# A change to a kernel

A Trainium2 kernel in raw Bass for eight cores. Each change is traced through the code before it is run; then its result is given, and at the end why.

## The inputs

From the reference program:

~~~python
D_MODEL = 1024
BATCH = 8
SEQ = 2048
DEPTH = 1
DEC_BATCH = 128
DEC_SEQ = 8
PAST_LEN = 16384
CONV_W = 4
LRU_WIDTH = D_MODEL
LRU_BLOCKS = 8
LRU_BLOCK = LRU_WIDTH // LRU_BLOCKS
LRU_C = 8.0
GDN_HEADS = 8
GDN_DK = 128
GDN_DV = 128
GDN_KEY_W = GDN_HEADS * GDN_DK
GDN_VAL_W = GDN_HEADS * GDN_DV
GDN_QKV_W = 2 * GDN_KEY_W + GDN_VAL_W
GDN_CHUNK = 64
NORM_EPS = 1e-6
IN_SPLITS = (LRU_WIDTH, LRU_WIDTH, GDN_QKV_W, GDN_VAL_W, GDN_HEADS, GDN_HEADS, D_MODEL, D_MODEL)
IN_WIDTH = sum(IN_SPLITS)
def setup_inputs(seed: int = 0) -> dict:
    key = jax.random.key(seed)
    ks = jax.random.split(key, 24)
    f32 = jnp.float32
    nrm = lambda k, shape, s: jax.random.normal(k, shape, f32) * s
    a_u = jax.random.uniform(ks[14], (DEPTH, LRU_WIDTH), f32, 0.9, 0.999)
    dt = jnp.exp(jax.random.uniform(ks[17], (DEPTH, GDN_HEADS), f32, np.log(0.001), np.log(0.1)))
    return {
        "x_prompt": nrm(ks[0], (BATCH, SEQ, D_MODEL), 1.0),
        "x_sample": nrm(ks[1], (DEC_BATCH, DEC_SEQ, D_MODEL), 1.0),
        "state_lru_conv": nrm(ks[2], (DEPTH, DEC_BATCH, CONV_W - 1, LRU_WIDTH), 1.0),
        "state_lru_h": nrm(ks[3], (DEPTH, DEC_BATCH, LRU_WIDTH), 0.5),
        "state_gdn_conv": nrm(ks[4], (DEPTH, DEC_BATCH, CONV_W - 1, GDN_QKV_W), 1.0),
        "state_gdn_S": nrm(ks[5], (DEPTH, DEC_BATCH, GDN_HEADS, GDN_DK, GDN_DV), 0.1),
        "norm_pre": 1.0 + nrm(ks[6], (DEPTH, D_MODEL), 0.05),
        "norm_post": 1.0 + nrm(ks[7], (DEPTH, D_MODEL), 0.05),
        "w_in": nrm(ks[8], (DEPTH, D_MODEL, IN_WIDTH), D_MODEL ** -0.5),
        "lru_conv_w": nrm(ks[9], (DEPTH, CONV_W, LRU_WIDTH), CONV_W ** -0.5),
        "lru_conv_b": nrm(ks[10], (DEPTH, LRU_WIDTH), 0.02),
        "lru_wa": nrm(ks[11], (DEPTH, LRU_BLOCKS, LRU_BLOCK, LRU_BLOCK), LRU_BLOCK ** -0.5),
        "lru_ba": nrm(ks[12], (DEPTH, LRU_WIDTH), 0.02),
        "lru_wx": nrm(ks[13], (DEPTH, LRU_BLOCKS, LRU_BLOCK, LRU_BLOCK), LRU_BLOCK ** -0.5),
        "lru_bx": nrm(ks[15], (DEPTH, LRU_WIDTH), 0.02),
        "lru_a_logit": jnp.log(a_u) - jnp.log1p(-a_u),
        "gdn_conv_w": nrm(ks[16], (DEPTH, CONV_W, GDN_QKV_W), CONV_W ** -0.5),
        "gdn_A_log": jnp.log(jax.random.uniform(ks[18], (DEPTH, GDN_HEADS), f32, 1.0, 16.0)),
        "gdn_dt_bias": dt + jnp.log(-jnp.expm1(-dt)),
        "gdn_norm_w": 1.0 + nrm(ks[19], (DEPTH, GDN_DV), 0.05),
        "w_br_lru": nrm(ks[20], (DEPTH, LRU_WIDTH, D_MODEL), LRU_WIDTH ** -0.5),
        "w_br_gdn": nrm(ks[21], (DEPTH, GDN_VAL_W, D_MODEL), GDN_VAL_W ** -0.5),
        "w_out": nrm(ks[22], (DEPTH, D_MODEL, D_MODEL), D_MODEL ** -0.5),
    }
~~~

## The kernel

This version passes the check below. Parts that the changes do not touch are left out, as marked.

~~~python
import numpy as np
import concourse.bass as bass
import concourse.mybir as mybir
from concourse.bass_utils import run_bass_kernel_spmd
from contextlib import ExitStack
F32 = mybir.dt.float32
BF16 = mybir.dt.bfloat16
F32R = mybir.dt.float32r
AF = mybir.ActivationFunctionType
ALU = mybir.AluOpType
NCORES = 8
D = 1024
KC = 8
# ... lines 14 to 25 left out
    def up(self, ins, by=1):
        ins.then_inc(self.sem, by)
        self.n += by
        return self.n
# ... lines 30 to 39 left out
def gdn_order():
    when = []
    def put(t, *task):
        when.append((t, len(when), task))
    starts, burst = [], []
    tp = tc = th = 0.0
    ends = [(0.0, 0.0)] * 3
    for k in range(20):
        full = k % 5 < 4
# ... lines 49 to 55 stand in the diff
        tp += 8 * gap
        tc = starts[-1][1] + 1.2 * (len(half) - 1) + 2.4 * (2 * levels(k) + 1 if full else 7)
        th += 36.0
        ends.append((tc, th))
    def next_burst(t):
        return min([b for b in burst if b > t] + [t + 100.0]) if t < burst[-1] else t
    for k in range(20):
        s = k % 5
        full = s < 4
        gap = 4.5 if full else 2.5
        tp, tc, th = starts[k]
        for n, (hh, j) in enumerate(((0, 1), (1, 1), (0, 0), (1, 0), (0, 2), (1, 2), (0, 3), (1, 3))):
            t = tp + n * gap
            put(t, "proj", k, hh, j)
            if j < 3:
                put(t - 1.0, "zin", k, hh, j)
# ... lines 72 to 83 stand in the diff
                put(t + 1.9, "wld", k // 5 + 1, hh, j)
        t = burst[k] - 1.1
        half = (0, 1) if full else (0,)
        put(tp, "rows", k)
        put(t + 0.1, "ssum", k)
        for x in half:
            put(t + 0.2 + 1.2 * x, "dec", k, x)
            put(t + 1.1 + 1.5 * x, "dexp", k, x)
        put(t + 1.2, "rs", k)
        put(t + 3.4, "lam", k)
        for x in half:
            put(t + 4.0 + 2.5 * x, "lms", k, x)
        e = 2.4
        for x in half:
            t = tc + 1.2 * x
            put(t, "tr", k, x)
            put(t + 0.5, "ktc", k, x)
            put(t + 0.5, "vrc", k, x)
            put(t + 1.2, "kgd", k, x)
# ... lines 103 to 123 left out
        if full:
            for c in range(4):
# ... lines 126 to 131 left out
                put(t + 0.6, "qc", k, x, cc)
                put(t + 1.4, "co", k, x, cc)
                put(t + 1.9, "ce", k, x, cc)
                put(t + 2.7, "s16c", k, x, cc)
                if cc == 1:
                    put(t + 3.4, "os", k, x)
                    put(t + 6.0, "orr", k, x)
                    t = next_burst(t + 6.5) + 0.7
                    put(t, "ors", k, x)
                    put(t + 2.2, "on", k, x)
                    put(t + 3.2, "ont", k, x)
                    put(t + 3.8, "go", k, x)
        else:
            for hh in range(2):
                t = th + 20.0 * hh
                put(tc if hh == 0 else t - 7.0, "sq", k, hh)
                put(t, "s1", k, hh)
                put(t + 1.6, "s1c", k, hh)
# ... lines 150 to 155 left out
                    put(t + 2.5 + 2.0 * q4, "km", k, hh, q4)
                    put(t + 4.6 + 2.0 * q4, "s4", k, hh, q4)
                    put(t + 5.2 + 2.0 * q4, "s5", k, hh, q4)
            t = th + 20.0 + 4.5
            put(t, "os", k, 0)
            put(t + 2.5, "orr", k, 0)
            t = next_burst(t + 3.0) + 0.7
            put(t, "ors", k, 0)
            put(t + 2.2, "on", k, 0)
            put(t + 3.2, "ont", k, 0)
            put(t + 3.8, "go", k, 0)
    return [task for t, i, task in sorted(when)]
class K:
    def __init__(self):
        self.nc = bass.Bass("TRN2", target_bir_lowering=False)
        self.st = ExitStack()
        self.nsb = 0
        self.live, self.idle = [], []
        self.seen = {e: {} for e in ("pe", "act", "dve", "pool", "sp")}
    def sig(self, name):
        if self.idle:
            s = Sig(name, *self.idle.pop())
        else:
            s = Sig(name, self.st.enter_context(self.nc.semaphore(name)), 0)
        self.live.append(s)
        return s
    def dsig(self, name):
        return Sig(name, self.st.enter_context(self.nc.semaphore(name)), 0)
# ... lines 184 to 186 left out
    def sb(self, ph, name, shape, dt=F32):
        self.nsb += 1
        return ph.enter_context(self.nc.sbuf_tensor("s%d_%s" % (self.nsb, name), shape, dt))
    def bank(self, i, a=0, b=512):
        return self.pst[i // 2][:, (i % 2) * 512 + a:(i % 2) * 512 + b]
# ... lines 192 to 197 left out
    def build(self):
        nc, st = self.nc, self.st
        with st:
            self.io()
            self.pst = [st.enter_context(nc.psum_tensor("ps%d" % i, [128, 1024], F32)) for i in range(4)]
# ... lines 203 to 214 left out
            self.lru_out = self.sb(st, "lru_out", [128, KC, TT], BF16)
# ... lines 216 to 218 left out
            self.merged = self.sb(st, "merged", [128, KC, TT], BF16)
# ... lines 220 to 226 left out
    def io(self):
# ... lines 228 to 237 left out
        self.winr, self.wba_d = i("winr", [64, 128, KC, 128]), i("wba", [128, KC, 16])
        self.wa_d, self.wx_d = i("wa", [128, 8, 128]), i("wx", [128, 8, 128])
        self.wbl_d, self.wbg_d = i("wbl", [8, 128, KC, 128]), i("wbg", [8, 128, KC, 128])
        self.wout_d = i("wout", [128, KC, D])
# ... lines 242 to 247 left out
    def persistent(self):
        st, sb = self.st, self.sb
        self.vecs = sb(st, "vecs", [128, NV])
# ... lines 251 to 256 stand in the diff
        self.lcT, self.h0T, self.gcT = sb(st, "lcT", [128, 8, 48]), sb(st, "h0T", [128, 8, 16]), sb(st, "gcT", [128, 24, 51])
        self.xn, self.gdn_out = sb(st, "xn", [128, KC, TT], BF16), sb(st, "gdn_out", [128, KC, TT], BF16)
        self.beta = sb(st, "beta", [128, NT, 8])
# ... lines 260 to 265 stand in the diff
        self.uincl, self.lstr = sb(ph, "uincl", [128, 128]), sb(ph, "lstr", [128, 128])
        self.uincl_b, self.lstr_b = sb(ph, "uinclb", [128, 128]), sb(ph, "lstrb", [128, 128])
        self.negA, self.dtb = sb(ph, "negA", [128, 8]), sb(ph, "dtbs", [128, 8])
    def phase_const(self, ph):
        nc, sb = self.nc, self.sb
# ... lines 271 to 275 left out
        loaded, st_in = self.dsig("const_in"), self.dsig("state_in")
        made, masks, blkp, blks = self.sig("mask_step"), self.sig("masks"), self.sig("blk_psum"), self.sig("blk_sbuf")
        stp, stc, dv, av = self.sig("state_psum"), self.sig("state_copied"), self.sig("const_dve"), self.sig("const_act")
        with nc.Block() as block:
# ... lines 280 to 290 left out
            def _(e):
                q = Eng(e, self.seen["pool"])
                def tri(t, sels):
                    made.up(e.memset(t[:], 1.0))
                    for pat, op, base, cm in sels:
# ... lines 296 to 301 stand in the diff
                tri(selT, [([[1, 128]], ALU.is_ge, 0, -8), ([[-1, 128]], ALU.is_ge, 7, 8)])
                tri(self.selc, [([[-8, 16]], ALU.is_ge, 0, 1), ([[8, 16]], ALU.is_ge, 7, -1)])
                tri(self.uincl, [([[1, 128]], ALU.is_ge, 0, -1)])
                tri(self.ustr, [([[1, 128]], ALU.is_gt, 0, -1)])
# ... lines 306 to 354 left out
    def phase_a(self, ph):
        nc, sb = self.nc, self.sb
        NB = 4
# ... lines 358 to 360 left out
        wba, zba = sb(ph, "wba16", [128, KC, 16], BF16), sb(ph, "zba", [128, NT, 16])
# ... lines 362 to 365 left out
        ones6, split, rtr, rcp, row_out = self.sig("g_ones"), self.sig("g_split"), self.sig("rows_psum"), self.sig("rows_sbuf"), self.dsig("rows_out")
        xin = [self.dsig("x_in%d" % i) for i in range(NB)]
        wba_in = self.dsig("wba_in")
        rs, av = self.sig("x_rstd"), self.sig("a_act")
# ... lines 370 to 372 left out
        with nc.Block() as block:
# ... lines 374 to 389 left out
            def _(e):
                q = Eng(e, self.seen["act"])
                for i in range(NT):
# ... lines 393 to 399 left out
                    rs.up(e.activation(out=c, in_=c, func=AF.Exp, scale=-0.5))
# ... lines 401 to 406 left out
                for b, (dst, n) in enumerate(((self.egc, 136), (self.kdc, 136), (self.eglb, 128), (self.eglS, 128))):
# ... lines 408 to 410 left out
            def _(e):
                q = Eng(e, self.seen["dve"])
                def evac(i):
                    q.wait_ge(xtr, i + 1)
                    xns.up(e.tensor_tensor(out=self.xn[:, :, i * 128:(i + 1) * 128],
                                           in0=self.bank16(i % 2).rearrange("p (k t) -> p k t", t=128),
                                           in1=self.vecs[:, V_NPRE:V_NPRE + 8].unsqueeze(2).broadcast_to([128, KC, 128]), op=ALU.mult))
                for i in range(NT):
                    q.wait_ge(rs, i + 1)
# ... lines 420 to 451 left out
            def _(e):
                q = Eng(e, self.seen["pe"])
                def zmm(i):
                    q.wait_ge(xns, i + 1)
                    for k in range(KC):
                        ins = e.matmul(self.bank(2, i * 16, i * 16 + 16), lhsT=self.xn[:, k, i * 128:(i + 1) * 128], rhs=wba[:, k, :],
                                       start=(k == 0), stop=(k == KC - 1))
                    zp.up(ins)
                for i in range(NT):
                    q.wait_ge(x16s, i + 1)
                    q.wait_ge(xns, i - 1)
                    for k in range(KC):
                        ins = e.transpose(out=self.bank16(i % 2)[:, k * 128:(k + 1) * 128], in_=x16[i % NB][:, k * 128:(k + 1) * 128],
                                          identity=self.idb[:])
# ... lines 466 to 474 left out
                for b, (m, mb) in enumerate(((self.uincl, self.uincl_b), (self.lstr, self.lstr_b))):
# ... lines 476 to 481 left out
                for i in range(6):
                    a, b = i // 3, i % 3
                    q.wait_ge(rcp, i - 2)
                    for t in range(b * 8, min(b * 8 + 8, NT)):
                        ins = e.transpose(out=self.bank16((0, 1, 7)[b])[0:48, (t % 8) * 128:(t % 8) * 128 + 128],
                                          in_=g6[a][:, t, :, :].rearrange("p h r -> p (h r)"), identity=self.idb[:])
                    rtr.up(ins)
    def phase_gdn(self, ph):
        nc, sb, sig = self.nc, self.sb, self.sig
# ... lines 491 to 493 left out
        for task in order:
# ... lines 495 to 500 left out
            if nm == "tr":
                units.append(task[1:])
            if nm in ("proj", "conv", "ssum", "dec", "ont"):
                wides.append(task)
        uidx = {u: i for i, u in enumerate(units)}
# ... lines 506 to 512 stand in the diff
        zbuf = [sb(ph, "gzb%d" % i, [128, 516], F32R) for i in range(3)]
        halo = sb(ph, "ghalo", [128, 6, 4], F32R)
        sqb = [[sb(ph, "gsq%d_%d" % (hh, j), [128, 512], BF16) for j in range(2)] for hh in range(2)]
        row = [sb(ph, "grow%d" % i, [6, 2, 512], BF16) for i in range(2)]
# ... lines 517 to 519 left out
        lam = [sb(ph, "glam%d" % i, [128, 4, 2]) for i in range(3)]
# ... lines 521 to 524 left out
        py = [[sb(ph, "gpy%d_%d" % (j, i), [128, 4, 2, 128], BF16) for j in range(2)] for i in range(2)]
        pt = [[sb(ph, "gpt%d_%d" % (j, i), [128, 4, 128], BF16) for j in range(2)] for i in range(2)]
# ... lines 527 to 532 left out
        on, junk = sb(ph, "gon", [128, 4, 128], BF16), sb(ph, "gjk", [128, 2, 128], BF16)
        ss4 = [sb(ph, "gss%d" % i, [128, 4]) for i in range(3)]
        s32, s16 = sb(ph, "s32", [128, 2, 128]), sb(ph, "s16", [128, 2, 128], BF16)
        s0 = sb(ph, "s0", [128, 16, 128])
# ... lines 537 to 543 stand in the diff
        def done(*task):
            return S[task[0]], num[task]
        def before(n, *task):
            return S[task[0]], num[task] - n
# ... lines 548 to 563 left out
        def m3(t, k):
            return t[:].unsqueeze(1).broadcast_to([128, nb(k), 128])
# ... lines 566 to 569 left out
        def v3(ap):
            return ap.rearrange("p (b t) -> p b t", t=128)
        def half(x, which):
# ... lines 573 to 587 left out
        def zdone(k, hh, j):
            return done("zcd" if j == 0 else "zca", k, hh, j)
        def zslot(task):
            return num[("conv",) + task[1:]] - 1
        def wide_read(o):
            if o[0] == "proj":
                return zdone(*o[1:]) if o[3] < 3 else done("silu", *o[1:])
            if o[0] == "conv":
                return done("silu", *o[1:])
            if o[0] == "ssum":
                return done("rs", *o[1:])
            if o[0] == "dec":
                return done("dexp", *o[1:])
            return done("go", *o[1:])
# ... lines 602 to 612 left out
        def zcopy(q, task, copy, count):
            k, hh, j = task[1:]
            ci, n, blk = zslot(task), ntok(k), 8 * j + heads(k) + hh
            z, b = zbuf[ci % 3], wbank(("proj", k, hh, j))
            q.wait_ge(*done("proj", k, hh, j))
            q.wait_ge(S["conv"], ci - 2)
            if ci >= 3 and seg(convs[ci - 3][0]) < 3:
                q.wait_ge(*done("hs", *convs[ci - 3]))
# ... lines 621 to 624 left out
            else:
                q.wait_ge(*done("zin", k, hh, j))
# ... lines 627 to 629 left out
        with nc.Block() as block:
            @block.sync
            def _(e):
                q = Eng(e, self.seen["sp"])
                for task in order:
                    nm, k = task[0], task[1]
                    if nm == "rows":
                        h, c0, n = heads(k), SEGS[seg(k)][0], ntok(k)
                        if k >= 1:
                            q.wait_ge(*done("dec", k - 1, 1 if seg(k - 1) < 4 else 0))
                        for d, t in ((self.grow_d[0], row[0]), (self.grow_d[1], row[1])):
# ... lines 641 to 652 left out
                        pgs_out.up(e.dma_start(out=self.o_pgs[heads(k):heads(k) + 2].rearrange("h k v -> k h v"), in_=s32[:]), 16)
                q.wait_ge(s0_out, 64 * 8)
                q.wait_ge(pgs_out, 16 * 4)
# ... lines 656 to 669 stand in the diff
                    nm, k = task[0], task[1]
                    if nm == "zin":
                        hh, j = task[2:]
                        ci, blk = zslot(task), 8 * j + heads(k) + hh
                        z = zbuf[ci % 3]
                        q.wait_ge(S["conv"], ci - 2)
                        if seg(k) == 0:
                            i = e.memset(z[:, 0:3].bitcast(F32), 0.0)
                        elif seg(k) < 4:
                            q.wait_ge(*done("hs", k - 1, hh, j))
# ... lines 680 to 684 left out
                    elif nm == "hs":
# ... lines 686 to 688 left out
                        q.wait_ge(*done("zin", k, hh, j))
                        S[nm].up(e.tensor_copy(out=halo[:, hh * 3 + j, 0:3], in_=z[:, 512:515]))
                    elif nm == "sqr":
                        hh, j = task[2:]
                        c = kq[k % 3][:, 0:nb(k) if seg(k) < 4 else 1, hh, 1 - j, :]
                        q.wait_ge(*done("silu", k, hh, j))
                        if k >= 1:
                            q.wait_ge(*done("ssum", k - 1))
                        S[nm].up(e.tensor_tensor(out=v3(sqb[hh][j][:, 0:ntok(k)]), in0=c, in1=c, op=ALU.mult))
# ... lines 698 to 704 stand in the diff
                        S[nm].up(diag(k, hh, j))
                    elif nm == "lam":
                        c, h = ntok(k) // 128, heads(k)
                        q.wait_ge(*done("rs", k))
                        if k >= 3:
                            q.wait_ge(*chain_done(k - 3))
                        t = lam[k % 3][:, 0:c, :]
# ... lines 712 to 714 left out
                    elif nm == "lms":
# ... lines 716 to 718 left out
                        q.wait_ge(*done("lam", k))
                        d = lv_.up(e.tensor_tensor(out=b4(gS[x][:, 0:n, :]), in0=m4(usm, k), in1=bs(lam[k % 3], k, x), op=ALU.mult))
                        q.wait_ge(lv_, d)
                        q.wait_ge(*done("dexp", k, x))
# ... lines 723 to 733 left out
                    elif nm == "y0":
                        x, n = task[2], nb(k)
                        q.wait_ge(v_q, num[("qa", k, x)])
                        S[nm].up(e.tensor_tensor(out=py[x][1][:, 0:n, 1, :], in0=m3(self.idb, k), in1=py[x][0][:, 0:n, 0, :], op=ALU.subtract))
# ... lines 738 to 758 left out
            def _(e):
# ... lines 760 to 766 left out
                for task in order:
                    nm, k = task[0], task[1]
                    if nm == "proj":
                        hh, j = task[2:]
                        c0, c1 = SEGS[seg(k)]
                        q.wait_ge(w_in[hh][j], 16 * (k // 5 + 1))
                        b = free_bank(task)
                        for kk in range(KC):
                            i = e.matmul(self.bank(b, 0, c1 - c0), lhsT=W[hh][j][:, kk, :], rhs=self.xn[:, kk, c0:c1], start=(kk == 0), stop=(kk == KC - 1))
                        S[nm].up(i)
                    elif nm == "conv":
# ... lines 778 to 780 left out
                        q.wait_ge(*done("zin", k, hh, j))
                        q.wait_ge(*((lv_, 6) if k < 5 else done("dcv", k // 5, hh, j)))
                        b = free_bank(task)
                        for i4 in range(4):
                            if seg(k) < 4:
                                src, dst = z[:, i4:i4 + n], self.bank(b, 0, n)
                            else:
                                src = z[:, 0:176].rearrange("p (s t) -> p s t", t=11)[:, :, i4:i4 + 8]
                                dst = self.bank(b, 0, 128).rearrange("p (s t) -> p s t", t=8)
                            i = e.matmul(dst, lhsT=dg[hh][j][:, i4, :], rhs=src, start=(i4 == 0), stop=(i4 == 3))
                        S[nm].up(i)
                    elif nm == "ssum":
                        b, c = free_bank(task), ntok(k) // 128
                        for a, j in ((0, 1), (1, 0)):
                            for hh in range(2):
                                q.wait_ge(*done("sqr", k, hh, j))
                                for t in range(c):
                                    o = a * 8 + t * 2 + hh
                                    i = e.matmul(self.bank(b, o, o + 1), lhsT=sqb[hh][j][:, t * 128:(t + 1) * 128], rhs=self.onesb[:, 0:1], start=True, stop=True)
                        S[nm].up(i)
                    elif nm == "dec":
                        x, n = task[2], nb(k)
                        mk = self.mneg if seg(k) < 4 else self.mneg_b
                        q.wait_ge(row_in, 32 * (k + 1))
# ... lines 805 to 813 stand in the diff
                        u, n = uidx[(k, x)], nb(k)
                        for hh in range(2):
                            q.wait_ge(*done("silu", k, hh, 1))
                            q.wait_ge(*done("silu", k, hh, 2))
                        q.wait_ge(*prior("ub", k, x))
                        q.wait_ge(*prior("wc", k, x))
                        for b in range(n):
                            e.transpose(out=self.bank16(half(x, 0))[:, b * 128:(b + 1) * 128], in_=kqv(k, x, b, 0), identity=self.idb[:])
                        for b in range(n):
                            i = e.transpose(out=self.bank16(half(x, 1))[:, b * 128:(b + 1) * 128], in_=vf[k % 2][:, 2 * x + b // 2, b % 2, :], identity=self.idb[:])
                        S[nm].up(i)
                    elif nm == "gram":
# ... lines 826 to 828 left out
                        for hh in range(2):
                            q.wait_ge(*done("silu", k, hh, 0))
# ... lines 831 to 833 left out
                    elif nm == "pt":
                        x, n = task[2], nb(k)
                        q.wait_ge(*done("qa", k, x))
                        for b in range(n):
                            i = e.transpose(out=self.bank16(half(x, 0))[:, b * 128:(b + 1) * 128], in_=py[x][0][:, b, 0, :], identity=self.idb[:])
                        S[nm].up(i)
                    elif nm == "d1":
                        x, n = task[2], nb(k)
                        q.wait_ge(*done("ptc", k, x))
                        for b in range(n):
                            e.matmul(self.bank(half(x, 0), b * 128, b * 128 + 128), lhsT=pt[x][0][:, b, :], rhs=py[x][0][:, b, 0, :], start=True, stop=True)
                        for b in range(n):
                            i = e.matmul(self.bank(half(x, 1), b * 128, b * 128 + 128), lhsT=py[x][0][:, b, 0, :], rhs=pt[x][0][:, b, :], start=True, stop=True)
                        S[nm].up(i)
                    elif nm == "lz":
# ... lines 849 to 854 left out
                        for b in range(n):
                            i = e.matmul(self.bank(half(x, 0), b * 128, b * 128 + 128), lhsT=pt[x][rd][:, b, :], rhs=py[x][rd][:, b, 1, :], start=True, stop=True)
                        S[nm].up(i)
                        if lv < levels(k):
                            for b in range(n):
                                i = e.matmul(self.bank(half(x, 1), b * 128, b * 128 + 128), lhsT=py[x][rd][:, b, 0, :], rhs=pt[x][rd][:, b, :],
                                             start=True, stop=True)
                            p_b.up(i)
                    elif nm == "lx":
# ... lines 864 to 866 left out
                        for b in range(n):
                            i = e.matmul(self.bank(half(x, 0), b * 128, b * 128 + 128), lhsT=pt[x][rd][:, b, :], rhs=py[x][rd][:, b, 0, :], start=True, stop=True)
                        S[nm].up(i)
                    elif nm == "uw":
# ... lines 871 to 873 left out
                        for b in range(n):
                            i = e.matmul(self.bank(half(x, 0), b * 128, b * 128 + 128), lhsT=py[x][L % 2][:, b, 1, :], rhs=vr[x][:, b, :], start=True, stop=True)
# ... lines 876 to 878 left out
                        for b in range(n):
                            i = e.matmul(self.bank(half(x, 1), b * 128, b * 128 + 128), lhsT=kg[x][:, b, :], rhs=py[x][L % 2][:, b, 1, :], start=True, stop=True)
# ... lines 881 to 906 left out
                    elif nm == "ont":
                        x, n = task[2], nb(k)
                        q.wait_ge(*done("on", k, x))
                        b = free_bank(task)
                        for t in range(n):
                            i = e.transpose(out=self.bank16(b)[:, t * 128:(t + 1) * 128], in_=on[:, t, :], identity=self.idb[:])
# ... lines 913 to 947 left out
            def _(e):
                q = Eng(e, self.seen["dve"])
                for task in order:
                    nm, k = task[0], task[1]
                    if nm == "zcd":
                        zcopy(q, task, lambda o, i: e.tensor_copy(out=o, in_=i), dv)
                    elif nm == "vrc":
                        x, n = task[2], nb(k)
                        q.wait_ge(*done("tr", k, x))
                        q.wait_ge(*done("rs", k))
                        S[nm].up(e.tensor_tensor(out=b4(vr[x][:, 0:n, :]), in0=b4(v3(self.bank16(half(x, 1))[:, 0:n * 128])), in1=bs(ir[k % 2], k, x), op=ALU.mult))
                    elif nm == "qa":
# ... lines 960 to 963 left out
                        q.wait_ge(*done("lms", k, x))
# ... lines 965 to 968 left out
                    elif nm == "d1e":
                        x, n = task[2], nb(k)
                        q.wait_ge(*done("d1", k, x))
                        dv.up(e.tensor_copy(out=py[x][1][:, 0:n, 0, :], in_=v3(self.bank(half(x, 0), 0, n * 128))))
                        S[nm].up(e.tensor_copy(out=pt[x][1][:, 0:n, :], in_=v3(self.bank(half(x, 1), 0, n * 128))))
                    elif nm == "ly":
# ... lines 975 to 978 left out
                        S[nm].up(e.tensor_tensor(out=py[x][lv % 2][:, 0:n, 1, :], in0=v3(self.bank(half(x, 0), 0, n * 128)),
                                                 in1=py[x][(lv - 1) % 2][:, 0:n, 1, :], op=ALU.add))
                    elif nm == "ub":
# ... lines 982 to 986 left out
                        S[nm].up(e.tensor_tensor(out=b4(ub[u % 3][:, 0:n, :]), in0=b4(v3(self.bank(half(x, 0), 0, n * 128))), in1=bs(lam[k % 3], k, x), op=ALU.mult))
# ... lines 988 to 996 left out
                    elif nm == "ce":
# ... lines 998 to 1009 left out
                        q.wait_ge(S["on"], o - 2)
# ... lines 1011 to 1015 left out
                    elif nm == "orr":
# ... lines 1017 to 1019 left out
                        q.wait_ge(*done("rs", k))
                        S[nm].up(e.scalar_tensor_tensor(out=ss4[o % 3][:, 0:n], in0=ss4[o % 3][:, 0:n], scalar=1.0 / 128,
                                                        in1=qe[k % 4][:, 2 * x:2 * x + n // 2, :].rearrange("p c h -> p (c h)"), op0=ALU.mult, op1=ALU.add))
                    elif nm == "on":
                        x, n = task[2], nb(k)
                        o = num[("os", k, x)] - 1
                        q.wait_ge(*done("ors", k, x))
                        q.wait_ge(*(done("ce", k, x, 1) if seg(k) < 4 else done("so", k, 1)))
                        q.wait_ge(S["ont"], num[task] - 1)
                        S[nm].up(e.tensor_tensor(out=on[:, 0:n, :], in0=ot[o % 3][:, 0:n, :], in1=ss4[o % 3][:, 0:n].unsqueeze(2).broadcast_to([128, n, 128]),
                                                 op=ALU.mult))
                    elif nm == "go":
                        x, n, h = task[2], nb(k), heads(k)
                        c0, c, b = tile0(k, x) * 128, nb(k) // 2, wbank(("ont", k, x))
                        q.wait_ge(*done("ont", k, x))
                        for hh in range(2):
                            q.wait_ge(*done("silu", k, hh, 3))
# ... lines 1037 to 1046 left out
                    elif nm == "so":
# ... lines 1048 to 1052 left out
                        q.wait_ge(S["on"], o - 2)
# ... lines 1054 to 1065 left out
            def _(e):
                q = Eng(e, self.seen["act"])
                for task in order:
                    nm, k = task[0], task[1]
                    if nm == "zca":
                        zcopy(q, task, lambda o, i: e.copy(out=o, in_=i), av)
                    elif nm == "silu":
# ... lines 1073 to 1075 left out
                        if j == 3:
                            q.wait_ge(*done("proj", k, hh, j))
                            src, dst = self.bank(wbank(("proj", k, hh, j)), 0, n), self.gdn_out[:, heads(k) + hh, c0:c1]
                        else:
                            q.wait_ge(*done("conv", k, hh, j))
                            src = v3(self.bank(wbank(("conv", k, hh, j)), 0, n))
# ... lines 1082 to 1089 left out
                        S[nm].up(e.activation(out=dst, in_=src, func=AF.Silu))
                    elif nm == "dexp":
                        x, n = task[2], nb(k)
                        q.wait_ge(*done("dec", k, x))
                        q.wait_ge(*prior("qa", k, x))
                        S[nm].up(e.activation(out=gD[x][:, 0:n, :], in_=v3(self.bank(wbank(("dec", k, x)), 0, n * 128)), func=AF.Exp))
                    elif nm == "rs":
                        c, b = ntok(k) // 128, wbank(("ssum", k))
                        sv = self.bank(b, 0, 16).rearrange("p (a c h) -> p a c h", a=2, h=2)
                        q.wait_ge(*done("ssum", k))
                        q.wait_ge(S["lam"], k)
# ... lines 1101 to 1109 left out
                    elif nm == "ktc":
# ... lines 1111 to 1113 left out
                        S[nm].up(e.copy(out=kt[x][:, 0:n, :], in_=v3(self.bank16(half(x, 0))[:, 0:n * 128])))
                    elif nm == "ptc":
                        x, n = task[2], nb(k)
                        q.wait_ge(*done("pt", k, x))
                        S[nm].up(e.copy(out=pt[x][0][:, 0:n, :], in_=v3(self.bank16(half(x, 0))[:, 0:n * 128])))
                    elif nm == "lb":
# ... lines 1120 to 1122 left out
                        S[nm].up(e.copy(out=pt[x][lv % 2][:, 0:n, :], in_=v3(self.bank(half(x, 1), 0, n * 128))))
                    elif nm == "lxe":
# ... lines 1125 to 1127 left out
                        S[nm].up(e.copy(out=py[x][lv % 2][:, 0:n, 0, :], in_=v3(self.bank(half(x, 0), 0, n * 128))))
                    elif nm == "wc":
# ... lines 1130 to 1132 left out
                        if seg(k) < 4:
                            if u >= 3:
                                q.wait_ge(*freed(u - 3))
                            S[nm].up(e.copy(out=wT[u % 3][:, 0:n, :], in_=v3(self.bank(half(x, 1), 0, n * 128))))
                        else:
                            q.wait_ge(S["s1"], 2 * (k // 5))
                            src = self.bank(half(x, 1), 0, 256).rearrange("p (h s t) -> p h s t", h=2, t=8)
                            av.up(e.copy(out=wq32[:, 0, :, 0, :], in_=src[:, 0, :, :]))
                            S[nm].up(e.copy(out=wq32[:, 1, :, 0, :], in_=src[:, 1, :, :]))
# ... lines 1142 to 1151 left out
                    elif nm == "ors":
# ... lines 1153 to 1158 left out
                    elif nm == "qc":
                        q.wait_ge(*done("cs", *task[1:]))
                        q.wait_ge(*qs_read(task))
                        S[nm].up(e.copy(out=qs[:], in_=v3(self.bank(7, 0, 256))))
# ... lines 1163 to 1172 left out
    def phase_lru(self, ph):
        nc, sb, sig = self.nc, self.sb, self.sig
# ... lines 1175 to 1177 left out
        wxs = [sb(ph, "lwx%d" % i, [128, KC, 128], BF16) for i in range(2)]
        wgs = [sb(ph, "lwg%d" % i, [128, KC, 128], BF16) for i in range(2)]
# ... lines 1180 to 1184 left out
        w_in, wx_in, wg_in = self.dsig("lru_w_in"), [self.dsig("lwx_in%d" % i) for i in range(2)], [self.dsig("lwg_in%d" % i) for i in range(2)]
# ... lines 1186 to 1193 left out
        at = {key: i for i, key in enumerate(seq)}
# ... lines 1195 to 1199 left out
        def last(n):
# ... lines 1201 to 1219 left out
        with nc.Block() as block:
            @block.gpsimd
            def _(e):
                q = Eng(e, self.seen["pool"])
                def load(g):
                    wx_in[g % 2].up(e.dma_start(out=wxs[g % 2][:], in_=self.winr[g]), 16)
                    wg_in[g % 2].up(e.dma_start(out=wgs[g % 2][:], in_=self.winr[8 + g]), 16)
                load(0)
                w_in.up(e.dma_start(out=wa[:], in_=self.wa_d), 16)
                w_in.up(e.dma_start(out=wx[:], in_=self.wx_d), 16)
                load(1)
                for nm, n, s in order:
                    g, i2 = n // 2, n % 2
                    if nm == "x" and s in (0, 2):
# ... lines 1234 to 1237 left out
                        else:
                            q.wait_ge(a_z, last(n - 1))
                            lv_.up(e.tensor_copy(out=zp[1][:, 0:3], in_=zp[0][:, 1024:1027]))
                            l_halo.up(e.tensor_copy(out=z3(n)[:, :, 0:3], in_=self.lcT[:, g, :].rearrange("p (s i) -> p s i", i=3)))
                    elif nm == "cv" and n % 2 == 1:
                        q.wait_ge(a_z, last(n))
                        l_stg.up(e.tensor_copy(out=self.stg_lc[:, g, 0:3], in_=zp[1][:, 1024:1027]))
                        l_stg.up(e.tensor_copy(out=self.stg_lc[:, g, 3:51].rearrange("p (s i) -> p s i", i=3), in_=z3(n)[:, :, 8:11]))
                    elif nm == "ea":
                        w = width(n)
                        if n % 2 == 1 and g < 6:
                            q.wait_ge(p_g, last(n))
# ... lines 1250 to 1276 left out
            def _(e):
                q = Eng(e, self.seen["pe"])
                for nm, n, s in order:
                    g, i2 = n // 2, n % 2
                    if nm in ("x", "gt"):
# ... lines 1282 to 1286 left out
                        for k in range(KC):
                            i = e.matmul(self.bank(b + j % 2, 0, c1 - c0), lhsT=w[g % 2][:, k, :], rhs=self.xn[:, k, c0:c1], start=(k == 0), stop=(k == KC - 1))
                        ps.up(i)
                    elif nm == "ri":
                        j = at[(n, s)]
                        c0, c1 = col(s)
                        q.wait_ge(w_in, 32)
# ... lines 1294 to 1298 left out
            def _(e):
                q = Eng(e, self.seen["act"])
                for nm, n, s in order:
# ... lines 1302 to 1314 left out
                    elif nm == "cv":
                        q.wait_ge(v_xc, n + 1)
                        q.wait_ge(p_ri, 2 * last(n - 2) if n >= 2 else 0)
# ... lines 1318 to 1333 left out
                    elif nm == "ea":
                        q.wait_ge(a_ri, 2 * last(n))
# ... lines 1336 to 1345 left out
            def _(e):
                q = Eng(e, self.seen["dve"])
                for nm, n, s in order:
                    g, i2 = n // 2, n % 2
                    if nm == "cv":
                        wc = [V[:, V_LCW + i * 8 + g:V_LCW + i * 8 + g + 1] for i in range(4)]
                        bc = V[:, V_LCB + g:V_LCB + g + 1]
                        q.wait_ge(a_z, last(n))
# ... lines 1354 to 1356 left out
                        src, dst = [zp[i2][:, i:i + 1024] for i in range(4)], xc[i2][:, 0:1024]
                        if n % 2 == 1:
                            src2, dst2 = [z3(n)[:, :, i:i + 8] for i in range(4)], xc[i2][:, 1024:1152].rearrange("p (s t) -> p s t", t=8)
                        for i in range(4):
# ... lines 1361 to 1366 left out
                            if i == 0:
                                dv.up(e.tensor_scalar(out=dst, in0=src[0], scalar1=wc[0], scalar2=bc, op0=ALU.mult, op1=ALU.add))
                            else:
                                (dv if i < 3 else v_xc).up(e.scalar_tensor_tensor(out=dst, in0=src[i], scalar=wc[i], in1=dst, op0=ALU.mult, op1=ALU.add))
# ... lines 1371 to 1376 left out
                    elif nm == "le":
# ... lines 1378 to 1392 left out
                        q.wait_ge(v_g, last(n))
# ... lines 1394 to 1396 left out
    def phase_merge(self, ph):
        nc, sb, sig = self.nc, self.sb, self.sig
        wm = [[sb(ph, "mw%d_%d" % (i, j), [128, KC, 128], BF16) for j in range(4)] for i in range(2)]
        s3, s4, t1, t2 = ([sb(ph, "m%s%d" % (n, i), [128, 512]) for i in range(2)] for n in ("s3", "s4", "t1", "t2"))
        w_in = [[self.dsig("mw_in%d_%d" % (i, j)) for j in range(4)] for i in range(2)]
        p_m, a_t, v_t, l_m = sig("m_psum"), sig("m_tanh"), sig("m_prod"), sig("merged")
        units = [(c, s) for c in range(8) for s in range(5)]
        src = [self.xn, self.xn, self.lru_out, self.gdn_out]
        with nc.Block() as block:
# ... lines 1406 to 1421 left out
            def _(e):
                q = Eng(e, self.seen["pe"])
                for u, (c, s) in enumerate(units):
                    c0, c1 = SEGS[s]
                    for j in range(4):
                        q.wait_ge(w_in[c % 2][j], 16 * (c // 2 + 1))
# ... lines 1428 to 1453 left out
    def phase_out(self, ph):
        nc, sb, sig = self.nc, self.sb, self.sig
        NB = 4
# ... lines 1457 to 1463 left out
        w_in, np_in, xr_in = self.dsig("wout_in"), self.dsig("npost_in"), [self.dsig("xr_in%d" % i) for i in range(NB)]
# ... lines 1465 to 1469 left out
        with nc.Block() as block:
# ... lines 1471 to 1501 left out
            def _(e):
# ... lines 1503 to 1506 left out
                q.wait_ge(w_in, 16)
# ... lines 1508 to 1548 left out
def kernel(x_prompt, x_sample, state_lru_conv, state_lru_h, state_gdn_conv, state_gdn_S,
# ... lines 1550 to 1553 left out
    winr = _f(wcat.reshape(KC, 128, 64, 128).transpose(2, 1, 0, 3))
# ... lines 1555 to 1593 left out
~~~

## The check

Each version is built for the chip and then run in the instruction-level simulator with its race detector on. The run must end, and the outputs must be finite and agree with the reference within bounds. A version can fail by a data race, a semaphore race, a deadlock, NaN or inf, wrong values, a read of memory that it has not written, or a refusal by the build. The simulator fills memory that was never written with NaN and refuses most reads of bytes that still belong to an earlier tile.

## Change 1, to the kernel above

~~~diff
--- before.py
+++ after.py
@@ -49,7 +49,7 @@
         half = (0, 1) if full else (0,)
         tp = max(tp, ends[-3][1] - 4.0)
         gap = 4.5 if full else 2.5
-        burst.append(tp + 4 * gap + 2.9)
+        burst.append(tp + 6 * gap)
         tc = max(tc, tp + 8 * gap, ends[-2][1] - (8.0 if k % 5 != 1 else 1.0))
         th = max(th, tc + 1.2 * (len(half) - 1) + 2.4 * (2 * levels(k) + 1 if full else 7))
         starts.append((tp, tc, th))
@@ -72,12 +72,14 @@
                 put(t + 1.9, "zcd" if j == 0 else "zca", k, hh, j)
                 if s < 3:
                     put(t + 2.6, "hs", k, hh, j)
-                put(t + 3.0, "conv", k, hh, j)
-                put(t + 4.1, "silu", k, hh, j)
+                t += gap
+                put(t + 1.9, "conv", k, hh, j)
+                put(t + 3.0, "silu", k, hh, j)
                 if j < 2:
-                    put(t + 4.9, "sqr", k, hh, j)
+                    put(t + 3.8, "sqr", k, hh, j)
                 if s == 4 and k < 19:
-                    put(t + 5.0, "dcv", k // 5 + 1, hh, j)
+                    put(t + 3.9, "dcv", k // 5 + 1, hh, j)
+                t -= gap
             else:
                 put(t + 2.0, "silu", k, hh, j)
             if s == 4 and k < 19:
@@ -251,6 +253,8 @@
         self.idf, self.idb = sb(st, "idf", [128, 128]), sb(st, "idb", [128, 128], BF16)
         self.onesb = sb(st, "onesb", [128, 2], BF16)
         self.ustr, self.ustr_b = sb(st, "ustr", [128, 128]), sb(st, "ustrb", [128, 128])
+        self.W = [[sb(st, "w%d_%d" % (j, hh), [128, KC, 128], BF16) for j in range(4)] for hh in range(2)]
+        self.w_in = [[self.dsig("w_in%d_%d" % (hh, j)) for j in range(4)] for hh in range(2)]
         self.mneg, self.mneg_b = sb(st, "mneg", [128, 128], BF16), sb(st, "mnegb", [128, 128], BF16)
         self.selc = sb(st, "selc", [128, 16])
         self.hb, self.hc = sb(st, "hb", [128, 16]), sb(st, "hc", [128, 8])
@@ -260,6 +264,8 @@
         self.egc, self.kdc = sb(st, "egc", [128, NT, 8]), sb(st, "kdc", [128, NT, 8])
         self.eglb, self.eglS = sb(st, "eglb", [128, 16, 8]), sb(st, "eglS", [128, 16, 8])
         self.stg_lc, self.stg_lh = sb(st, "stg_lc", [128, 8, 51]), sb(st, "stg_lh", [128, 8, 17])
+    def load_w(self, e, hh, j, src):
+        self.w_in[hh][j].up(e.dma_start(out=self.W[hh][j][:], in_=src), 16)
     def early(self, ph):
         sb = self.sb
         self.onesf = sb(ph, "onesf", [128, 128])
@@ -296,6 +302,9 @@
                         q.wait_ge(made, made.n)
                         made.up(e.affine_select(out=t[:], in_=t[:], pattern=pat, compare_op=op, fill=0.0, base=base,
                                                 channel_multiplier=cm))
+                for j in (1, 0, 2, 3):
+                    for hh in range(2):
+                        self.load_w(e, hh, j, self.winr[16 + 8 * j + hh])
                 tri(self.idf, [([[-1, 128]], ALU.is_equal, 0, 1)])
                 q.wait_ge(made, made.n)
                 made.up(e.tensor_copy(out=self.idb[:], in_=self.idf[:]))
@@ -506,7 +515,7 @@
         wide = {task: i for i, task in enumerate(wides)}
         reads = [task for task in order if task[0] in ("qc", "sc")]
         convs = [task[1:] for task in wides if task[0] == "conv"]
-        W = [[sb(ph, "gw%d_%d" % (j, hh), [128, KC, 128], BF16) for j in range(4)] for hh in range(2)]
+        W, w_in = self.W, self.w_in
         dg = [[sb(ph, "gdg%d_%d" % (j, hh), [128, 4, 128], F32R) for j in range(3)] for hh in range(2)]
         kq = [sb(ph, "gkq%d" % i, [128, 4, 2, 2, 128], BF16) for i in range(3)]
         vf = [sb(ph, "gvf%d" % i, [128, 4, 2, 128], BF16) for i in range(2)]
@@ -537,7 +546,6 @@
         kdm = [sb(ph, "kdm%d" % i, [128, 4, 128], BF16) for i in range(2)]
         wq32 = sb(ph, "wq32", [128, 2, 16, 2, 8])
         wsq = sb(ph, "wsq", [128, 2, 128])
-        w_in = [[self.dsig("w_in%d_%d" % (hh, j)) for j in range(4)] for hh in range(2)]
         s0_in, s0_out, pgs_out, row_in = self.dsig("s0_in"), self.dsig("s0_out"), self.dsig("pgs_out"), self.dsig("row_in")
         p_b, p_u, p_ws = sig("lv_b"), sig("u_psum"), sig("ws_psum")
         v_q, v_s32, dv, av, lv_ = sig("gram_q"), sig("s32"), sig("gdn_dve"), sig("gdn_act"), sig("gdn_pool")
@@ -656,14 +664,10 @@
             @block.gpsimd
             def _(e):
                 q = Eng(e, self.seen["pool"])
-                def load_w(pr, hh, j):
-                    w_in[hh][j].up(e.dma_start(out=W[hh][j][:], in_=self.winr[16 + 8 * j + 2 * pr + hh]), 16)
                 def diag(pr, hh, j):
                     blk = 8 * j + 2 * pr + hh
                     w4 = V[:, V_GCW:V_GCW + 96].rearrange("p (i b) -> p i b", b=24)[:, :, blk:blk + 1].broadcast_to([128, 4, 128])
                     return e.tensor_tensor(out=dg[hh][j][:], in0=self.idf[:].unsqueeze(1).broadcast_to([128, 4, 128]), in1=w4, op=ALU.mult)
-                for hh, j in ((0, 1), (1, 1), (0, 0), (1, 0), (0, 2), (1, 2), (0, 3), (1, 3)):
-                    load_w(0, hh, j)
                 for hh, j in ((0, 1), (1, 1), (0, 0), (1, 0), (0, 2), (1, 2)):
                     d = lv_.up(diag(0, hh, j))
                 for task in order:
@@ -698,7 +702,7 @@
                     elif nm == "wld":
                         hh, j = task[2:]
                         q.wait_ge(*done("proj", 5 * k - 1, hh, j))
-                        load_w(k, hh, j)
+                        self.load_w(e, hh, j, self.winr[16 + 8 * j + 2 * k + hh])
                     elif nm == "dcv":
                         hh, j = task[2:]
                         q.wait_ge(*done("conv", 5 * k - 1, hh, j))
@@ -805,9 +809,10 @@
                         b = free_bank(task)
                         for t in range(n):
                             c = (2 * x + t // 2) * 128
-                            o = self.bank(b, t * 128, t * 128 + 128)
-                            e.matmul(o, lhsT=row[0][:, t % 2, c:c + 128], rhs=row[1][:, t % 2, c:c + 128], start=True, stop=False)
-                            i = e.matmul(o, lhsT=self.idb[:], rhs=mk[:], start=False, stop=True)
+                            e.matmul(self.bank(b, t * 128, t * 128 + 128), lhsT=row[0][:, t % 2, c:c + 128], rhs=row[1][:, t % 2, c:c + 128],
+                                     start=(t == 0), stop=False)
+                        for t in range(n):
+                            i = e.matmul(self.bank(b, t * 128, t * 128 + 128), lhsT=self.idb[:], rhs=mk[:], start=False, stop=(t == n - 1))
                         S[nm].up(i)
                     elif nm == "tr":
                         x = task[2]
~~~

### Trace

1. The hunks, in order.
- `burst.append`: tp+4·gap+2.9 becomes tp+6·gap. This moves "ssum", "dec", "dexp", "rs", "lam" and "lms", and, through `next_burst`, "ors", "on", "ont" and "go".
- "conv", "silu", "sqr" and "dcv" move later by gap−1.1; `t` is restored afterwards.
- `self.W` (8 tiles of 2 KiB) and `self.w_in` (8 semaphores) become persistent.
- `load_w` becomes a method, and the first eight loads move into `phase_const` on gpsimd.
- `W, w_in = self.W, self.w_in`; the local tiles, semaphores and `load_w` go; "wld" calls the method.
- "dec": `start` only for t = 0, the mask matmuls follow in a second loop, and `stop` comes on the last.

2. Delayed conv against the three `zbuf` slots. "zin" n is at tp+n·gap−1.0 and waits for conv n−3, which is now at tp+(n−2)·gap+1.9. For gap 4.5 and n = 3 that is tp+12.5 against tp+6.4. For gap 2.5 it is tp+6.5 against tp+4.4. For n = 5 and gap 2.5 it is 11.5 against 9.4. The last conv is at tp+6·gap+1.9, before the next segment's first "zin" at tp+8·gap−1.0. No later task is awaited here.

3. sqr, ssum and the chain. The last "sqr" (n = 3) is at tp+4·gap+3.8: 21.8, or 13.8 for gap 2.5. "ssum" is at tp+6·gap−1.0: 26.0, or 14.0. "rs" at tp+27.1 (15.1) precedes "vrc" at tc+0.5, since tc ≥ tp+8·gap. The second "lms" at tp+32.4 precedes tc ≥ tp+36, and the short segment's at tp+17.9 precedes tp+20. "dcv" n is at tp+(n+1)·2.5+3.9, before the next pair's conv n at tp+20 or more plus (n+1)·4.5+1.9. These stay ordered.

4. "dec". Does one `start` serve four column blocks? The t = 0 matmul clears the bits of the whole bank. Blocks t = 1..3 find clear bits on disjoint columns and overwrite; the second loop then adds the mask. The Trainium skill's PSUM page names this idiom: first_mm only on the first matmul issued in that bank and quadrant. With n = 2 the same holds. Correct.

5. Weights. Names and shapes match: for pair 0, `16 + 8 * j + hh` is the old index. Each semaphore still gets 16 per load, and PE waits `16 * (k // 5 + 1)`. "wld" waits for proj 5k−1 before overwriting. The DMAs stay on gpsimd. Persistent growth is 16 KiB in every other phase; those phases' tile lists are partly left out, so no total can be formed.

6. What does the later burst do to "on"? Each "on" frees `ot[o % 3]` and `ss4[o % 3]`, and the lines near "ce" and "so" hold `q.wait_ge(S["on"], o - 2)`, meaning unit o−3 has been through "on". All of these run in the DVE queue in the global order, so a "ce" placed before the "on" it awaits would stop that queue for good. Times are needed.

7. Start times. `levels(k)` is left out; taking 6 for full segments, the first rows are k = 0: tp 0, tc 36, th 68.4; k = 1: tp 36, tc 72, th 104.4; k = 2: tp 72, th 140.4; k = 3: tp 108, th 176.4; k = 4: tp 144, th 212.4; k = 5: tp max(164, 176.4−4) = 172.4, th 248.4. From there th advances 36 per segment and `tp = max(tp, ends[-3][1] - 4.0)` binds: k = 6 tp 208.4, th 284.4; k = 7 tp 244.4, th 320.4; k = 8 tp 280.4, th 356.4; k = 9 tp 316.4, th 392.4; k = 10 tp max(336.4, 352.4) = 352.4. In this steady part tp(k) = th(k−2)−4, whatever the level count, as long as th binds.

8. Bursts there. New: k = 9 at 316.4+15 = 331.4; k = 10 at 352.4+27 = 379.4, a gap of 48. Old: 329.3 and 373.3, a gap of 44.

9. Units k = 7 and k = 8. The base `t` of each chunk is in left-out lines 126 to 131; four chunks in `th += 36.0` with `x, cc` give th+9·c. Unit (7, 0): its cc = 1 chunk has t = 329.4, and `next_burst(t + 6.5)` looks past 335.9. Burst k = 9 at 331.4 is already gone, so it goes to 379.4: "ors" 380.1, "on" 382.3. The units after it are (7, 1), (8, 0) and (8, 1). Unit (8, 1) is o+3 and shares its `ot` slot. Its first "ce" (cc = 0, c = 2) has t = 374.4, so "ce" is at 376.3.

10. Order on DVE: "ce"(8, 1, 0) at 376.3, then "on"(7, 0) at 382.3. Before the change "on" was at 373.3+0.7+2.2 = 376.2, ahead of "ce" by 0.1. The new burst reverses them by 6.0.

11. Does "ce" really carry the wait? "on" reads `ot[o % 3]` and waits for `done("ce", k, x, 1)`, so "ce" is what fills `ot`. The branch body is partly left out, so line 1010 could instead belong to "os". The twin line under "so", whose completion "on" awaits in the short segment, points to a guard on `ot`. If "ce" has it, DVE waits for S["on"] ≥ o−2 while the only increment comes from a later instruction of its own queue: no progress. If only "os" has it (383.4+3.4 = 386.8, after 382.3), "ce" would overwrite `ot` before "on" reads it, and values would be wrong. Neither reading leaves the slot safe.

12. Are shifted first rounds exempt? For k = 2, 3, 4 the k = 4 burst is at 159, past unit (2, 0)'s 155.9, so the first round escapes; the second pair meets the fault.

13. Remaining: wide banks. At gap 2.5, ssum 14.0, dec 14.1, conv 14.4, proj 15.0; the readers "dexp" 15.0 and "rs" 15.1 need PE work issued before 14.4, an earlier unit's "qa" and the previous segment's "lam", among others. The bank map is left out; no cycle appears.

14. Weighing. The reversal of "ce" and "on" in the DVE queue holds on every schedule, given chunk bases of th+9·c, and should stop the kernel. Wrong values come second, if the guard sits elsewhere. An SBUF refusal from the 16 KiB is possible but cannot be shown. The forecast is a deadlock in the GDN phase around k = 8.

Verdict before the run: it deadlocks (chance of passing: 17 in 100).

### Result

The version deadlocked.

~~~text
DeadlockException: Deadlock detected!
simulate(): machine quiescent with 5 timeline(s) still parked — deadlock:
  Core 0: DVE waits for PE, PE waits for DVE.
  Core 0: DVE is stuck at I-10881 (EventSemaphore, just before kernel.py:1034): ont (Sem161) is 1 and must be >= 2. PE I-3818 (Matmult, kernel.py:917) would add 1, but comes 10 instructions after I-3808, where PE is stuck; 34 more instructions would add to it.
  Core 0: PE is stuck at I-3808 (EventSemaphore, just before kernel.py:907): cv (Sem152) is 7 and must be >= 8. DVE I-10885 (TensorScalarPtr, kernel.py:999) would add 1, but comes 4 instructions after I-10881, where DVE is stuck; 56 more instructions would add to it.
  Core 0: PL is stuck at I-1234 (EventSemaphore, just before kernel.py:750): s32 (Sem184) is 7 and must be >= 8. DVE I-10890 (TensorScalarPtr, kernel.py:1010) would add 1, but comes 9 instructions after I-10881, where DVE is stuck; 72 more instructions would add to it.
  Core 0: SP is stuck at I-835 (EventSemaphore, just before kernel.py:649): masks (Sem111) is 26 and must be >= 27. PE I-4072 (Matmult, kernel.py:815) would add 1, but comes 264 instructions after I-3808, where PE is stuck; 27 more instructions would add to it.
  Core 0: ACT is stuck at I-13432 (EventSemaphore, just before kernel.py:1128): lv_b (Sem180) is 28 and must be >= 29. PE I-3834 (Matmult, kernel.py:865) would add 1, but comes 26 instructions after I-3808, where PE is stuck; 215 more instructions would add to it.
~~~

## Trying a fix

DVE stands in "on" at `q.wait_ge(S["ont"], num[task] - 1)`, the third "on" needing a second "ont". The PE stands before it at cv, 7 of 8; DVE issues that cv after the waiting "on". `next_burst` gives units (0, 1) and (1, 0) one burst, so both "on" precede both "ont" by 1.0. The moved `burst.append` line likely drops chunk (1, 1, 1) into that gap. Each "ont" must directly follow its "on", in both segment branches; placing "on" at "ont"'s time leaves the wide order alone. Steps 9 and 10 remain: with `levels` likely 7, units (2, 0) and (7, 0) wait 43.5 for a burst, past the "ce" that reuses their `ot` slot. Such units must not wait for a burst.

~~~diff
--- before.py
+++ after.py
@@ -59,5 +59,6 @@
         ends.append((tc, th))
     def next_burst(t):
-        return min([b for b in burst if b > t] + [t + 100.0]) if t < burst[-1] else t
+        b = min([b for b in burst if b > t] + [t + 100.0])
+        return b if b - t < 36.0 else t
     for k in range(20):
         s = k % 5
@@ -141,5 +142,5 @@
                     t = next_burst(t + 6.5) + 0.7
                     put(t, "ors", k, x)
-                    put(t + 2.2, "on", k, x)
+                    put(t + 3.2, "on", k, x)
                     put(t + 3.2, "ont", k, x)
                     put(t + 3.8, "go", k, x)
@@ -164,5 +165,5 @@
             t = next_burst(t + 3.0) + 0.7
             put(t, "ors", k, 0)
-            put(t + 2.2, "on", k, 0)
+            put(t + 3.2, "on", k, 0)
             put(t + 3.2, "ont", k, 0)
             put(t + 3.8, "go", k, 0)
~~~

Equal times and adjacent indices give the order on, ont, on, ont, so each "on" awaits only an earlier "ont". Units with a burst 36 or more away go at once; their "ont" falls where no projection or convolution is placed. By the computed times every "on" then precedes the third later unit's "ce". The left-out bank map and `levels` remain risks; the 16 KiB of later phases does not, since the build got through. A pass is expected. Chance of passing: 77 in 100.

The patched version passed the check.

The run confirms that the cycle is gone and that nothing behind it failed. The patched version was not run on a chip. Putting "ont" straight behind "on" cures it: by the computed times units (0, 1) and (1, 0) still share their burst, so the other hunk does not touch this cycle. "Must directly follow" above is too strict; an "ont" anywhere between its own "on" and the next "on" closes no such cycle. The 36.0 limit rests on a guess at `levels` and on left-out chunk bases, and was not tested alone. Given up: "on" comes 1.0 later, and units (2, 0), (7, 0) and, by the same arithmetic, (12, 0) no longer meet a burst.

## Why change 1 failed

The deciding rule is the code's: the single `on` buffer makes each "on" wait for the preceding "ont", and every queue issues in list order. So an "on" may be listed before the preceding "ont" only if nothing that the PE issues up to that "ont" needs work that DVE issues after the "on".

With `levels` at 7, the running `tc` gives k = 1 a tc of 73.2 and a th of 110.4. With chunks at th+9·c, its last one starts at 137.4 and its "co" falls at 138.8. The moved burst puts "on" at 137.9 and "ont" at 138.9, around it. The earlier kernel also shared a burst, 128.9, with "on" at 131.8 and "ont" at 132.8. Chunk 2, from 128.4, had its "co" at 129.8, and the last chunk was still to come. Only that timing protected these lines. Both assumptions rest on left-out lines; the order is the message's.

A chip would hang too: by the Trainium skill's tensor engine page, VectorE is strict FIFO and TensorE pulls forward only weight loads.

The trace in hindsight. The outcome was forecast, but from another cause: steps 9 to 11 pair "on"(7, 0) with "ce"(8, 1) inside DVE, while the run stopped on a cycle between DVE and PE. Moving the burst (steps 6 and 8) was the right lead.

Step 7 takes six levels; seven fit the stop better, and k = 1 then has th 110.4.
Step 12, "the first round escapes": false; the stop is at unit (1, 0). Its own numbers give 135 to both (0, 1) and (1, 0). With seven levels unit (2, 0) looks past 163.1 and misses the burst at 159 as well.
Step 13, "no cycle appears": it speaks of the wide banks, and no report contradicts that. The cycle closes through `S["ont"]`, a wait that no step weighs.
Step 14, "around k = 8": it was k = 1.

Steps 9 and 10 rest on left-out chunk bases, step 11 on an unseen guard. Their DVE-only stop was neither reached nor refuted, since the patched version also changed the delays that would bring it about. The 16 KiB fits: the patched version passed with it.

To carry over. When a change moves the times that sort tasks into in-order queues, check, for each single buffer, whether task n of the writer is still listed after task n−1 of its reader, especially where two units round to the same slot. If it is not, look at what the reader's queue issues before that task: if any of it waits for work listed after the writer's task in the writer's queue, the cycle is closed.
